# A change to a kernel

A Trainium2 kernel in Tile. Each change is traced through the code before it is run; then its result is given, and at the end why.

## The inputs

From the reference program:

~~~python
D_MODEL = 2048
BATCH = 1
SEQ = 256
DEPTH = 1
N_Q_HEADS = 32
N_KV_HEADS = 4
GROUP = N_Q_HEADS // N_KV_HEADS
HEAD_DIM = 64
ATTN_WIDTH = N_Q_HEADS * HEAD_DIM
KV_WIDTH = N_KV_HEADS * HEAD_DIM
WINDOW = 128
BLOCK = 128
NEG_INF = -1e30
N_BUCKETS = 32
MAX_DISTANCE = 128
LRU_WIDTH = D_MODEL
LRU_BLOCKS = 16
LRU_BLOCK_W = LRU_WIDTH // LRU_BLOCKS
CONV_WIDTH = 4
LRU_C = 8.0
D_FF = 4 * D_MODEL
EPS = 1e-6
IN_SPLITS = (LRU_WIDTH, LRU_WIDTH, ATTN_WIDTH, KV_WIDTH, KV_WIDTH, D_MODEL, D_MODEL)
IN_WIDTH = sum(IN_SPLITS)
DEPTH_2 = 2
HEAD_DIM_2 = 128
H_FOX = 6
H_DSA = 6
H_MEM = 4
D_FOX = H_FOX * HEAD_DIM_2
D_DSA = H_DSA * HEAD_DIM_2
D_MEMG = H_MEM * HEAD_DIM_2
D_MIX = D_FOX + D_DSA + D_MEMG
IDX_HEADS = 16
IDX_DIM = 64
INDEX_TOPK = 256
N_MEM = 256
Q_BLOCK = 128
ROPE_THETA = 10000.0
LN_EPS = 1e-5
ALPHA = (2 * DEPTH_2) ** 0.25
BETA = (8 * DEPTH_2) ** -0.25
NEG = -1e30
N_IN = sum(SPLITS)
_drawn_inputs = setup_inputs
def setup_inputs(seed=0):
    out = dict(first_inputs(seed))
    for name, value in second_inputs(seed + 1).items():
        if name != "x":
            out[name + "_2"] = value
    return out
def setup_inputs(seed=0):
    import zlib
    import numpy as np
    out = dict(_drawn_inputs(seed))
    spreads = {}
    factors = {'norm1_g': 8.0,
     'conv_b': 5.41,
     'lru_wa': 2.68,
     'lru_ba': 8.0,
     'lru_bx': 8.0,
     'attn_sinks': 8.0,
     'rel_bias': 3.42,
     'norm2_g': 5.761,
     'final_g': 2.689,
     'mem_2': 3.666,
     'b_forget_2': 40.752,
     'w_mem_kv_2': 3.523}
    for name, (base, spread) in spreads.items():
        noise = np.random.default_rng([zlib.crc32(name.encode()), seed]).standard_normal(out[name].shape)
        drawn = base * np.exp(spread * noise) if base else spread * noise
        out[name] = __import__('jax').numpy.asarray(drawn.astype(out[name].dtype))
    for name, factor in factors.items():
        out[name] = (out[name] * factor).astype(out[name].dtype)
    return out
~~~

## The kernel

This version passes the check below. Parts that the changes do not touch are left out, as marked.

~~~python
import math
from collections import deque
from contextlib import ExitStack
import numpy as np
import concourse.bass as bass
import concourse.tile as tile
from concourse import mybir
from concourse.masks import make_identity
F32 = mybir.dt.float32
F32R = mybir.dt.float32r
AF = mybir.ActivationFunctionType
OP = mybir.AluOpType
AX = mybir.AxisListType
P = 128
S = 256
# ... lines 16 to 20 left out
HALF = 4
T4 = 5
SEGS = [(0, 8), (8, 16)]
MODE_A = 3
RATE = 0.5
PE_WAIT = 8
SKEW = 32
ALPHA = 4.0 ** 0.25
GELU = math.sqrt(2.0 / math.pi)
V_NAMES = ["norm1_g", "conv_w0", "conv_w1", "conv_w2", "conv_w3", "conv_b", "lru_ba", "lru_bx",
           "lru_lambda", "norm2_g", "final_g", "ln_gain0", "ln_gain1", "ln_bias0", "ln_bias1"]
V_AT = {n: 16 * i for i, n in enumerate(V_NAMES)}
V_BADA = 16 * len(V_NAMES)
# ... lines 34 to 40 stand in the diff
BASE_2 = dict(fq=0, fk=768, fv=1536, fg=2304, f_logit=3072, dq=3078, dk=3846, dv=4614, dg=5382,
              iq=6150, ik=7174, iw=7238, mq=7254, mg=7766)
ORDER_1 = ([f"{a}{4 * g + i}" for g in range(4) for a in ("lx", "lg") for i in range(4)]
           + ["k0", "k1", "v0", "v1"] + [f"q{i}" for i in range(16)])
BASE_1 = dict(lx=0, lg=2048, q=4096, k=6144, v=6400, ga=6656, gb=8704)
class Unit:
    def __init__(self, src, rhs, evac, kc0=0, nk=KC, mode=2, load=None):
        self.rhs, self.evac, self.kc0, self.nk, self.mode = rhs, evac, kc0, nk, mode
        self.load = load or Load(src, nk)
        self.at = self.load.units * nk
        self.load.units += 1
        self.load.native = mode == 4
class Load:
    def __init__(self, src, nk):
        self.src, self.nk, self.units, self.raw, self.tag, self.done = src, nk, 0, None, "w", []
    @property
    def blocks(self):
        return self.units * self.nk
    @property
    def pieces(self):
        return 0 if self.native else (self.blocks + 7) // 8
class Job:
    def __init__(self, gen):
# ... lines 64 to 71 stand in the diff
    def __init__(self, ctx, tc, t, out, taps=None):
        self.tc, self.nc, self.t, self.out, self.taps = tc, tc.nc, t, out, taps or {}
        pool = lambda name, **kw: ctx.enter_context(tc.tile_pool(name=name, bufs=1, **kw))
        self.sb = pool("sb")
        self.pp = pool("pp", space=bass.MemoryType.PSUM)
        self.dr = pool("dr", space=bass.MemoryType.DRAM)
        self.entries = []
        self.conc = 2
        self.n = 0
    def tile(self, shape, tag, bufs, dtype=F32):
        self.n += 1
        return self.sb.tile(shape, dtype, tag=tag, name=f"{tag}_{self.n}", bufs=bufs)
    def one(self, shape, name, dtype=F32):
        return self.sb.tile(shape, dtype, tag=name, name=name, bufs=1)
    def b32(self, shape, dtype=F32):
        return self.tile(shape, "b32", 3, dtype)
    def pair(self):
        return self.b32([P, KC, 2 * S], F32R)
# ... lines 90 to 97 left out
    def bank(self):
        self.n += 1
        return self.pp.tile([P, 512], F32, tag="sd", name=f"sd_{self.n}", bufs=5)
# ... lines 101 to 109 left out
    def act(self, out, a, func, **kw):
        self.nc.scalar.activation(out, a, func, **kw)
    def split(self, dst, src):
        n = dst.shape[-1] // 2
        hi = dst[..., :n]
        self.act(hi, src, AF.Copy)
        self.tt(dst[..., n:], src, hi.bitcast(F32), OP.subtract)
    def vec(self, name):
        return self.vecs[:, V_AT[name]:V_AT[name] + 16]
    def tap(self, name, ap):
        if name in self.taps:
            self.nc.sync.dma_start(self.taps[name], ap)
# ... lines 122 to 128 stand in the diff
        self.entries.append(("G", (col, early)))
    def L(self, dst, src):
        self.entries.append(("L", (dst, src)))
    def X(self, fn, end=False):
        self.entries.append(("E" if end else "X", fn))
    def task(self, gen, first=False):
        self.tasks.insert(0 if first else len(self.tasks), Job(gen))
    def advance(self, pe, tasks=True):
        for job in self.evacs[::-1] + (self.tasks[:self.conc] if tasks else []):
            if (job.wants == "pe") == pe and (not pe or self.now >= job.after):
                job.step(self.now)
        self.evacs = [j for j in self.evacs if not j.over]
        self.tasks = [j for j in self.tasks if not j.over]
    def flush(self):
        while self.evacs:
            for job in self.evacs:
                job.step()
            self.evacs = [j for j in self.evacs if not j.over]
# ... lines 147 to 155 stand in the diff
        for i, (kind, e) in enumerate(self.entries):
            if kind == "W":
                new = [u.load for u in e if u.at == 0]
                loads += new
                conv += [(i, x, p) for p in range(2) for x in new if p < x.pieces]
            elif kind in "GL":
                loads.append((kind, e))
                if kind == "G":
                    conv.append((i, e, 0))
        tiles, pending = {}, deque()
        at = dict(load=0, conv=0, out=0, early=0, pieces=0)
        def load():
            while at["load"] < len(loads):
                e = loads[at["load"]]
                if isinstance(e, Load):
# ... lines 171 to 173 left out
                    e.raw = self.tile([P, D], "raw", RAW)
                    dst = e.raw[:, :e.blocks * P]
                    if e.units == 1:
                        self.nc.sync.dma_start(dst, e.src.rearrange("p k n -> p (k n)"))
                    else:
                        self.nc.sync.dma_start(dst.rearrange("p (u x) -> p u x", u=e.units),
                                               e.src.rearrange("u p k n -> p u (k n)"))
                elif e[0] == "L":
                    self.nc.sync.dma_start(e[1][0](), e[1][1])
                else:
                    col, early = e[1]
                    src = self.t["w_ada"][col]
                    if early:
# ... lines 187 to 189 left out
                        pair = self.tile([P, 1024], "wh", HALF), self.tile([P, 1024], "wl", HALF)
                        for n, x in enumerate(pair):
                            self.nc.sync.dma_start(x, src[:, n * 1024:(n + 1) * 1024])
                        tiles[e[1]] = pair
# ... lines 194 to 197 left out
                        tiles[e[1]] = self.tile([P, D], "raw", RAW)
                        self.nc.sync.dma_start(tiles[e[1]], src)
                at["load"] += 1
        def freed(what="out"):
            at[what] -= 1
            load()
        def product(e):
# ... lines 205 to 207 left out
            if early:
                w = self.sm(1)
                for n, (half, to) in enumerate(zip(x, (dst, w))):
# ... lines 211 to 216 left out
        def convert(until, pieces):
            while at["conv"] < len(conv):
# ... lines 219 to 227 left out
                if e.tag == "w":
                    if at["pieces"] >= pieces:
                        return
                    at["pieces"] += 1
                    wh, wl = self.tile([P, 1024], "wh", HALF, F32R), self.tile([P, 1024], "wl", HALF, F32R)
                else:
                    wh, wl = (self.tile([P, 1024], "t4", T4, F32R) for _ in range(2))
                at["conv"] += 1
                src = e.raw[:, p * 1024:min(p * 1024 + 1024, e.blocks * P)]
                n = src.shape[-1]
                self.act(wh[:, :n], src, AF.Copy)
                e.done.append((wh, wl))
                pending.append((e, p, src, wh[:, :n], wl[:, :n]))
        def settle(n=0):
            while len(pending) > n:
                e, p, src, wh, wl = pending.popleft()
                self.tt(wl, src, wh.bitcast(F32), OP.subtract)
                if p == e.pieces - 1:
                    freed()
        load()
        order = [i for i, (kind, e) in enumerate(self.entries) if kind == "W"]
        later = dict(zip(order, order[2:] + [1 << 30] * 2))
        used, credit = 0, 0
        for i, (kind, e) in enumerate(self.entries):
            if kind in "XE":
                def more():
                    settle()
                    convert(i, used + HALF)
                    settle()
                self.more = more
                if kind == "X":
                    more()
                else:
                    convert(i, 0)
                e()
                more()
            if kind != "W":
# ... lines 265 to 272 stand in the diff
            ps = self.mm(e)
            self.now += len(e) * e[0].nk
            for u in e:
                if u.mode == 4:
                    freed()
            nxt = next((k for k, _ in self.entries[i + 1:] if k in "WE"), "E")
            for n in range(2):
                credit += e[0].nk * len(e)
                self.advance(False, credit >= KC)
                credit -= KC * (credit >= KC)
                settle()
                convert(later[i], used + HALF + ((own * (n + 1) + 1) // 2 if nxt == "W" else 0))
            used += own
            for u, p in zip(e, ps):
                parts = [p[:, :S]] + ([p[:, S:]] if u.mode == 2 else [])
                self.evacs.append(Job(u.evac(parts)))
        self.drain()
# ... lines 290 to 298 stand in the diff
                first, last = k == 0, k == u.nk - 1
                if u.mode == 4:
                    mm(ps[:, :S], u.load.raw[:, k * P:(k + 1) * P], rhs, start=first, stop=last)
                    continue
                at = u.at + k
                wh, wl = (x[:, at % 8 * P:at % 8 * P + P] for x in u.load.done[at // 8])
                if u.mode == 2:
                    mm(ps, wh, rhs, start=first, stop=False)
                else:
                    mm(ps[:, :S], wh, rhs[:, :S], start=first, stop=False)
                    mm(ps[:, :S], wh, rhs[:, S:], start=False, stop=False)
                mm(ps[:, :S], wl, rhs[:, :S], start=False, stop=last)
        return out
    def total(self, parts, out=None):
        if len(parts) == 1:
            if out is None:
                return parts[0]
            self.act(out, parts[0], AF.Copy)
            return out
        t = self.t1()
        self.act(t, parts[1], AF.Copy)
# ... lines 320 to 323 left out
    def column_sums(self, accs):
        b = self.bank()
        last = len(accs[0]) - 1
        for n, acc in enumerate(accs):
            for qt in range(2):
                c = 2 * n + qt
                for m in range(last + 1):
                    self.nc.tensor.matmul(b[:, c:c + 1], acc[m][:, qt * P:(qt + 1) * P], self.ones[:, 0:1],
                                          start=m == 0, stop=m == last)
        return b
    def over_partitions(self, dst, col):
        for qt in range(2):
            self.nc.tensor.matmul(dst[:, qt * P:(qt + 1) * P], col[:, qt:qt + 1].to_broadcast([P, P]), self.ident,
                                  start=True, stop=True)
    def rsqrt(self, v, eps):
        w = self.sm(8)
        u, y, z = w[:, 0:2], w[:, 2:4], w[:, 4:6]
        self.ts(u, v, eps, OP.add)
        self.act(y, u, AF.Sqrt)
        self.nc.vector.reciprocal(y, y)
        self.tt(z, y, y, OP.mult)
        self.stt(z, u, -0.5, z, OP.mult, OP.mult)
        self.stt(y, z, 1.5, y, OP.add, OP.mult)
        return y
    def rms(self, acc):
        b = self.column_sums([acc])
        y = self.rsqrt(b[:, 0:2], 1e-6)
        r = self.bank()[:, :S]
        self.over_partitions(r, y)
        return r
    def warm_sqrt(self):
        self.act(self.zero2, self.zero, AF.Sqrt)
    def attend(self, seg, scores, bias, sink, values, done):
# ... lines 357 to 359 left out
        ss = [self.bank(), self.bank()]
        for j in range(2):
            for qt, keys, at in seg:
                scores(j, qt, keys, ss[j][:, at:at + keys])
# ... lines 364 to 367 left out
        for j in range(2):
            for qt, keys, at in seg:
                c = 2 * j + qt
                if bias is None:
                    nc.vector.tensor_reduce(mx[:, c:c + 1], ss[j][:, at:at + keys], axis=AX.X, op=OP.max)
# ... lines 373 to 397 left out
        for j in range(2):
            for qt, keys, at in seg:
# ... lines 400 to 403 left out
                else:
                    self.act(p, p, AF.Copy, scale=rec[:, c:c + 1])
        yield "pe"
        tps = []
        for j in range(2):
            tp = self.bank()
            cols = []
            for kt in range(2):
                for qt, keys, at in seg:
                    if kt * P < keys:
                        n = len(cols) * P
                        nc.tensor.transpose(tp[:, n:n + P], s[:, j, at + kt * P:at + (kt + 1) * P], self.ident)
                        cols.append((kt, qt))
            tps.append(tp)
        yield
        pt = s
        for j in range(2):
            self.act(pt[:, j, :width], tps[j][:, :width], AF.Copy)
        yield "pe"
        late = P if len(cols) == 3 else 0
        o = self.bank()
        for j in range(2):
            v, dst = values(j, o)
# ... lines 427 to 429 left out
        done(o)
    def start(self):
# ... lines 432 to 458 left out
        self.h = self.pair()
        self.kvmem = {}
        self.r1 = self.one([P, S], "r1")
# ... lines 462 to 464 left out
    def norm_x(self):
        yield
        q = [self.t1() for _ in range(2)]
        for kc in range(KC):
            self.act(q[kc % 2], self.x0[:, kc], AF.Square)
            if kc == 0:
                self.nc.vector.tensor_copy(self.r1, q[0])
            else:
                self.tt(self.r1, self.r1, q[kc % 2], OP.add)
# ... lines 474 to 476 left out
        b = self.column_sums([[self.r1]])
        yield
        y = self.rsqrt(b[:, 0:2], 1e-6)
        yield "pe"
        r = self.bank()
        self.over_partitions(r, y)
        yield
        self.act(self.r1, r[:, :S], AF.Copy)
        self.r1_ready = True
    def h_chunk(self, kc):
        m, b, g = self.mod, self.vecs[:, V_BADA:], self.vec("norm1_g")
        one = lambda x, at: x[:, at + kc:at + kc + 1]
        while not self.r1_ready:
# ... lines 490 to 496 left out
        self.tt(v, self.x0[:, kc], self.r1, OP.mult)
        yield
        self.act(v, v, AF.Identity, scale=w[:, 0:1], bias=one(m, 0))
        self.act(self.h[:, kc, :S], v, AF.Copy)
# ... lines 501 to 511 left out
    def small(self):
# ... lines 513 to 519 left out
        x, e, s, z, acc, l = (self.sm() for _ in range(6))
# ... lines 521 to 531 left out
        ps = self.bank()
# ... lines 533 to 548 left out
    def to_rows(self, vt, dst, c):
        yield "pe"
        b = self.bank()
# ... lines 552 to 554 left out
        self.act(dst[:, :, c:c + P], b[:, :S].rearrange("p (a b) -> p a b", a=2), AF.Copy)
    def mem_unit(self, l, i):
# ... lines 557 to 569 left out
        self.W(self.t["w_mem"][l, i], lambda: self.memx, evac, mode=4)
    def split_begin(self):
        self.part = self.b32([P, 32, S])
    def part_unit(self, name, seg, first, last, load):
        kind, n = name[:2], int(name[2:])
        part = lambda: self.part[:, n + 16 * (kind == "lg")]
        def evac(parts):
            yield
            v = parts[0]
            if first:
                self.act(part(), v, AF.Copy)
            elif not last:
                self.tt(part(), part(), v, OP.add)
            else:
                yield from (self.lx_done if kind == "lx" else self.lg_done)(n, part(), v)
        self.W(None, lambda: self.h, evac, kc0=seg[0], nk=seg[1] - seg[0], mode=3, load=load)
    def lx_done(self, n, a, b):
# ... lines 587 to 596 left out
        assert self.lru_at + 2 > n // 4
# ... lines 598 to 608 left out
    def lg_done(self, n, a, b):
        assert self.lru_at + 2 > n // 4
# ... lines 611 to 622 left out
    def lru_group(self, g):
        nc = self.nc
        while self.lru_at < g:
# ... lines 626 to 630 left out
        for _ in range(3):
            yield
        for i in range(0, 4, 2):
            yield "pe"
            bs = [self.bank(), self.bank()]
# ... lines 636 to 667 left out
        while self.gates_done[g] < 4:
# ... lines 669 to 672 left out
        if g == 3:
            yield
            self.rec = self.pair()
            for n in range(0, 16, 2):
                yield
                self.split(self.rec[:, n:n + 2], self.part[:, n:n + 2])
            self.lru_over = True
    def k_unit(self, n):
        def evac(parts):
# ... lines 682 to 688 left out
            for j in range(2):
                for d in range(2):
                    self.act(self.kd[64 * d:64 * d + 64, 2 * n + j], k[64 * j:64 * j + 64], AF.Copy)
# ... lines 692 to 698 left out
    def q_unit(self, n):
        def evac(parts):
            yield
            if n == 0:
                self.q = self.b16([P, KC, S])
                self.attp = None
                self.attended = []
            q = yield from self.total(parts)
            yield
            self.act(self.q[:, n], q, AF.Copy, scale=0.125)
            self.task(self.local_attention(n))
        return evac
    def local_attention(self, n):
# ... lines 712 to 721 left out
        def scores(j, qt, keys, out):
            r = slice(64 * j, 64 * j + 64)
            nc.tensor.matmul(out, self.q[r, n, qt * P:(qt + 1) * P], self.kd[r, g, :keys], start=True, stop=True)
        def values(j, o):
            return lambda kt: self.va[:, kt, 64 * g:64 * g + 64], o[64 * j:64 * j + 64, :S]
        def done(o):
            if self.attp is None:
                self.act(self.q[:, n], o[:, :S], AF.Copy)
                self.attended.append(n)
            else:
                self.split(self.attp[:, n], o[:, :S])
        yield from self.attend([(0, P, 0), (1, S, P)], scores, lambda j, qt, keys: bt[:, j, S - keys:],
                               (self.sinks[:, 2 * n:2 * n + 2], self.sinks[:, 32 + 2 * n:34 + 2 * n]), values, done)
    def block1(self):
# ... lines 736 to 738 left out
        done = [0]
        def g(n, early=False):
            for _ in range(n):
                if gs:
                    self.G(gs.popleft(), early)
                    if len(gs) % 2 == 0:
                        kc = done[0]
                        done[0] += 1
                        self.X(lambda kc=kc: self.task(self.h_chunk(kc)))
        for n in range(16):
            self.mem_unit(*mem[n])
            if n == 1:
                self.L(lambda: self.x0, t["xT"])
                self.X(lambda: (self.task(self.norm_x()), self.task(self.small())))
            elif n > 1:
                g(1 + (n % 4 == 3), True)
        self.X(self.flush)
# ... lines 756 to 758 left out
        self.X(self.split_begin)
        unit = dict(k=self.k_unit, v=self.v_unit, q=self.q_unit)
        def whole(name):
            self.W(t["w_in"][ORDER_1.index(name)], lambda: self.h, unit[name[0]](int(name[1:])), mode=3)
        rest = deque(range(32, 96))
        owed = [0.0]
        def some(rate):
            owed[0] += rate
            while owed[0] >= 1 and rest:
                owed[0] -= 1
                self.G(rest.popleft())
        for si, (k0, k1) in enumerate(cuts):
            while done[0] < k1:
                g(1)
            self.X(self.drain)
            first, last = si == 0, si == len(cuts) - 1
            need = 2 * (cuts[si + 1][1] - done[0]) if not last else 0
            group = 16 // (k1 - k0)
            for n, name in enumerate(lg):
# ... lines 778 to 781 left out
                if not last and (n + 1) * need // 32 > n * need // 32:
                    g((n + 1) * need // 32 - n * need // 32)
# ... lines 784 to 810 left out
        def yb_evac(n):
            def evac(parts):
                yield
                if n == 0:
                    self.mg = self.pair()
# ... lines 816 to 820 left out
                self.act(self.mg[:, n, :S], m, AF.Copy)
                yield
                self.tt(self.mg[:, n, S:], m, self.mg[:, n, :S].bitcast(F32), OP.subtract)
# ... lines 824 to 827 left out
                if n == 14:
                    self.warm_sqrt()
                x = self.x[:, n]
                for p in parts:
                    self.stt(x, p, self.gate1[:, n:n + 1], x, OP.mult, OP.add)
                yield from self.squares(n)
            return evac
        for n in range(16):
            some(RATE)
            self.W(t["w_in"][len(ORDER_1) + n], lambda: self.h, ga_evac(n), mode=MODE_A)
        def lru_ready():
            self.flush()
# ... lines 840 to 848 stand in the diff
            self.W(t["w_lru_out"][n], lambda: self.rec, ya_evac(n), mode=MODE_A)
        def att_pair():
            self.tap("rec", self.rec[:, :, :S].bitcast(F32))
            self.attp = self.pair()
            done = list(self.attended)
            def convert():
                for n in done:
                    self.split(self.attp[:, n], self.q[:, n])
                    yield
            self.task(convert())
        self.X(self.flush)
        self.X(att_pair)
        for n in range(16):
            some(RATE)
            self.W(t["w_in"][len(ORDER_1) + 16 + n], lambda: self.h, gb_evac(n), mode=MODE_A)
        def att_ready():
            self.drain()
            self.x = self.b16([P, KC, S])
            self.nc.scalar.dma_start(self.x, t["xT"])
        self.X(att_ready)
        for n in range(16):
            some(RATE)
            self.W(t["w_attn_out"][n], lambda: self.attp, yb_evac(n), mode=MODE_A)
        def merged_ready():
            self.flush()
            self.tap("att", self.attp[:, :, :S].bitcast(F32))
            self.tap("merged", self.mg[:, :, :S].bitcast(F32))
# ... lines 876 to 879 left out
        self.X(merged_ready)
        for n in range(16):
            some(RATE)
            self.W(t["w_out"][n], lambda: self.mg, wo_evac(n), mode=MODE_A)
        def norm2():
            self.flush()
# ... lines 886 to 889 left out
            r = self.rms([self.r1, self.sq])
            self.h = self.pair()
# ... lines 892 to 896 left out
            def affine(kc, v):
# ... lines 898 to 901 left out
                self.act(self.h[:, kc, :S], v, AF.Copy)
# ... lines 903 to 905 left out
        while len(rest) > 16:
            self.G(rest.popleft())
        self.X(norm2, end=True)
        hid = {}
        h = lambda: self.h
        def f1_evac(c, n):
            def evac(parts):
                yield
                if n == 0:
                    hid[c] = self.pair()
# ... lines 916 to 922 left out
                self.act(hid[c][:, n, :S], r, AF.Copy)
# ... lines 924 to 926 left out
        def f2_evac(c, n):
            def evac(parts):
                yield
                x = self.x[:, n]
                for p in parts:
                    self.stt(x, p, self.gate2[:, n:n + 1], x, OP.mult, OP.add)
                if c == 3:
                    yield
                    if n == 0:
                        self.xp = self.pair()
                    self.act(self.xs[:, n], x, AF.Identity, scale=self.vec("final_g")[:, n:n + 1], bias=self.zero)
                    yield from self.squares(n)
                    yield
                    self.split(self.xp[:, n], self.xs[:, n])
            return evac
        def ff1(c):
            units = [(t["w_ff1"][16 * c + n], h, f1_evac(c, n)) for n in range(16)]
            if c == 0:
                self.K([Unit(*u) for u in units[:2]])
                units = units[2:]
            for u in units:
                some(0.55)
                self.W(*u)
        def ff2(c):
            for n in range(16):
                self.W(t["w_ff2"][c, n], lambda: hid[c], f2_evac(c, n))
        def gate2():
            self.load_cons()
            self.gate2 = self.one([P, 16], "gate2")
            self.tt(self.gate2, self.mod[:, 80:96], self.vecs[:, V_BADA + 80:V_BADA + 96], OP.add)
            self.xs = self.b16([P, KC, S])
        ff1(0)
        ff1(1)
        while rest:
            self.G(rest.popleft())
        self.X(gate2)
# ... lines 963 to 967 left out
        self.X(self.flush)
        ff2(3)
    def squares(self, n):
        x = self.x[:, n]
        if n == 0:
            self.act(self.r1, x, AF.Square)
# ... lines 974 to 976 left out
        if n == 15:
            self.sq = q
            return
        yield
        self.tt(self.r1, self.r1, q, OP.add)
    def rope(self, out, v, c, s, scale=None):
        w = self.t1()
        k = {} if scale is None else dict(scale=scale)
        self.act(w[:64], v[64:], AF.Copy, **k)
        self.act(w[64:], v[:64], AF.Copy, **k)
        if scale is None:
            self.tt(out, v, c, OP.mult)
        else:
            self.stt(out, v, scale, c, OP.mult, OP.mult)
        yield
        self.tt(w, w, s, OP.mult)
        self.tt(out, out, w, OP.add)
    def load_cons(self):
        cons = self.tile([P, 1542], "blk", 1)
        self.nc.scalar.dma_start(cons, self.t["cons"])
        at = lambda c, n=S: cons[:, c:c + n]
        self.mask, self.rc, self.rs, self.ic, self.isn = (at(c) for c in (C_MASK, C_RC, C_RS, C_IC, C_IS))
# ... lines 999 to 1013 stand in the diff
                            self.tt(self.x[:, m], self.x[:, m], self.r1, OP.mult)
                    self.tap("xb2", self.x)
                self.task(residual())
            a, b, w = self.b32([P, 8192]), self.b32([P, 8192]), self.b16([P, 4096])
            rows = lambda x, at, n: x[:, at * S:(at + n) * S].rearrange("p (a b) -> p a b", a=n)
            L.update(dq=rows(a, 0, 6), dk=rows(a, 6, 6), kmem=rows(a, 12, 4), iq=rows(a, 16, 8),
                     fq=rows(a, 16, 6), fk=rows(a, 22, 6), mq=rows(a, 28, 4))
            two = lambda at, n: b[:, at:at + 2 * n].rearrange("p (a b) -> p a b", a=2)
            L.update(dv=two(0, 768), fv=two(1536, 768), vmem=two(3072, 512), y=rows(b, 16, 16))
            L.update(kpad=w[:, 0:512].rearrange("p (a b) -> p a b", a=2), sc=w[:, 512:896], sel=w[:, 896:1280],
                     wi=w[:, 1280:1312], cl=w[:, 1536:1792], cr=w[:, 1792:2048],
                     rel=[w[:, 2048:2560], w[:, 2560:3072]], csh=w[:, 3072:3328], s12=w[:, 3328:3840],
                     s4=w[:, 3840:4096])
            nc.scalar.dma_start(L["kmem"], self.kvm[l, 0].rearrange("p (a b) -> p a b", a=4))
            nc.scalar.dma_start(L["vmem"], self.kvm[l, 1].rearrange("p (a b) -> p a b", a=2))
            for x in (L["kpad"], L["cl"], L["cr"]):
                nc.gpsimd.memset(x, 0.0)
            nc.gpsimd.memset(L["cl"][32:38], 1.0)
            nc.gpsimd.memset(L["cr"][0:6], 1.0)
        self.X(begin)
# ... lines 1034 to 1039 stand in the diff
                else:
                    self.stt(out, v, scale, self.r1, OP.mult, OP.mult)
                return out
            if scale is None:
                return (yield from self.total(parts, self.t1() if out is None else out))
            v = yield from self.total(parts)
            self.ts(out, v, scale, OP.mult)
            return out
        def misc_evac(parts):
            yield
            v = yield from whole(parts)
            k, w = self.t1(), self.t1()
            yield
            self.act(w[0:32], v[32:64], AF.Copy)
            self.act(w[32:64], v[0:32], AF.Copy)
            u, z = L["rel"][0][:, :S], L["rel"][0][:, S:]
            self.act(u[0:16], v[96:112], AF.Copy, scale=0.25)
            self.act(z[0:6], v[64:70], AF.Copy)
# ... lines 1058 to 1064 left out
            b = self.bank()
# ... lines 1066 to 1068 left out
            for d in range(2):
                self.act(L["kpad"][32 * d:32 * d + 32, d], k[0:32], AF.Copy)
                self.act(L["kpad"][64 + 32 * d:96 + 32 * d, d], k[32:64], AF.Copy)
            nc.vector.tensor_copy(L["wi"], b[:, :32])
        def forget(z):
# ... lines 1074 to 1082 left out
            nc.gpsimd.memset(q, 1.0)
            yield
            nc.vector.tensor_tensor_scan(L["cl"][0:6], q, z, 0.0, OP.mult, OP.add)
            yield
            self.act(L["cr"][32:38], L["cl"][0:6], AF.Copy, scale=-1.0)
        def index():
            for i in range(8):
                yield "pe"
                bs = []
                for qt in range(2):
                    keys = (qt + 1) * P
                    b = self.bank()
                    o = b[:, :2 * keys].rearrange("p (a b) -> p a b", a=2)
# ... lines 1096 to 1101 stand in the diff
                    self.act(L["rel"][qt][:, :2 * keys], bs[qt][:, :2 * keys], AF.Relu, scale=0.125)
                yield
                for qt in range(2):
                    keys, at = (qt + 1) * P, qt * P
                    for d in range(2):
                        w = L["wi"][:, 16 * qt + 2 * i + d:16 * qt + 2 * i + d + 1]
                        base = self.mask[:, S - keys:] if i == 0 and d == 0 else L["sc"][:, at:at + keys]
                        self.stt(L["sc"][:, at:at + keys], L["rel"][qt][:, d * keys:(d + 1) * keys], w, base,
                                 OP.mult, OP.add)
            for r in range(8):
                for at, keys in ((0, P), (P, S)):
                    m = self.sm(8)
                    nc.vector.max(m, L["sc"][:, at:at + keys])
                    nc.vector.match_replace(L["sc"][:, at:at + keys], m, L["sc"][:, at:at + keys], LOW)
                yield
            self.ts(L["sel"], L["sc"], LOW, OP.is_equal, 1.0, OP.subtract)
            for at, keys in ((0, P), (P, S)):
                self.stt(L["sel"][:, at:at + keys], L["sel"][:, at:at + keys], -BIG, self.mask[:, S - keys:],
                         OP.mult, OP.add)
            L["indexed"] = True
        causal = [(0, P, 0), (1, S, P)]
        def heads(q, k, v, h, y):
            def scores(j, qt, keys, out):
                nc.tensor.matmul(out, L[q][:, h + j, qt * P:(qt + 1) * P], L[k][:, h + j, :keys],
                                 start=True, stop=True)
            def values(j, o):
# ... lines 1128 to 1145 stand in the diff
                self.ts(r, L["cr"], self.delta[:, h + j:h + j + 1], OP.mult)
                rh.append(r)
            def scores(j, qt, keys, out):
                nc.tensor.matmul(out, L["fq"][:, h + j, qt * P:(qt + 1) * P], L["fk"][:, h + j, :keys],
                                 start=True, stop=False)
                nc.tensor.matmul(out, L["cl"][:, qt * P:(qt + 1) * P], rh[j][:, :keys], start=False, stop=True)
            yield from self.attend(causal, scores, lambda j, qt, keys: self.mask[:, S - keys:], None, values, done)
        scale = P ** -0.5
        def evac(kind, n):
            def iq(parts):
                yield
                v = yield from whole(parts)
                yield
                yield from self.rope(L["iq"][:, n], v, self.ic, self.isn)
                if n == 7:
                    self.task(index())
            def dq(parts):
                yield
                v = yield from whole(parts)
                yield
                yield from self.rope(L["dq"][:, n], v, self.rc, self.rs, scale)
            def dk(parts):
                yield
                v = yield from whole(parts)
                yield
                yield from self.rope(L["dk"][:, n], v, self.rc, self.rs)
            def v(parts):
                yield
                x = yield from whole(parts)
                yield from self.to_rows(x, L[kind], n * P)
                if n % 2:
# ... lines 1177 to 1191 stand in the diff
                self.act(th, g, AF.Tanh, scale=0.5)
                yield
# ... lines 1194 to 1226 stand in the diff
        def sums(n):
            d = self.x[:, n]
            if n == 15:
                self.sq = self.t1()
                self.act(self.sq, d, AF.Square)
            elif n:
                self.tt(L["s12"][:, :S], L["s12"][:, :S], d, OP.add)
                q = self.t1()
                self.act(q, d, AF.Square)
                yield
                self.tt(L["s12"][:, S:], L["s12"][:, S:], q, OP.add)
            else:
                self.act(L["s12"][:, :S], d, AF.Copy)
                self.act(L["s12"][:, S:], d, AF.Square)
        def first_sums():
# ... lines 1242 to 1246 left out
            b = self.bank()
            nc.tensor.matmul(b[:, :S], self.ones, s4, start=True, stop=True)
            yield
            self.act(L["csh"], b[:, :S], AF.Copy, scale=4.0)
# ... lines 1251 to 1254 left out
        def o_evac(n):
            def evac(parts):
                yield
                if n == 14:
                    self.warm_sqrt()
                z = self.x[:, n]
                self.stt(z, z, ALPHA, parts[0], OP.mult, OP.add)
                for p in parts[1:]:
                    self.tt(z, z, p, OP.add)
                if n == 3:
                    yield from first_sums()
                    L["shift"] = True
                if n > 3:
                    while "shift" not in L:
                        yield
                    self.tt(z, z, L["csh"], OP.subtract)
                    yield
# ... lines 1272 to 1279 stand in the diff
            b = self.column_sums([[s1, self.x[:, 15]], [s2, self.sq]])
            w = self.sm()
            m, v = w[:, 0:2], w[:, 2:4]
            nc.vector.tensor_copy(m, b[:, 0:2])
            self.tt(v, m, m, OP.mult)
            self.tt(v, b[:, 2:4], v, OP.subtract)
            y = self.rsqrt(v, 1e-5)
            mr = self.bank()
            self.over_partitions(mr[:, :S], m)
            self.over_partitions(mr[:, S:], y)
            x, self.x = self.x, self.b16([P, KC, S])
            if l == 0:
                self.xp = self.pair()
# ... lines 1293 to 1299 left out
            def affine(n, u):
                self.act(self.x[:, n], u, AF.Identity, scale=gain[:, n:n + 1], bias=bias[:, n:n + 1])
                if l == 0:
                    self.act(self.xp[:, n, :S], self.x[:, n], AF.Copy)
                elif n % 4 == 3:
# ... lines 1305 to 1311 left out
        self.X(norm, end=True)
def body(tc, t, out, taps=None, blocks=2):
    with ExitStack() as ctx:
# ... lines 1315 to 1318 left out
        if blocks > 1:
# ... lines 1320 to 1322 left out
def tiled(w):
    k, n = w.shape
    return np.ascontiguousarray(w.reshape(k // P, P, n // P, P).transpose(2, 1, 0, 3))
# ... lines 1326 to 1357 left out
def columns_2(w):
    n = []
    for name in ORDER_2:
        kind = name.rstrip("0123456789")
        if kind == "misc":
# ... lines 1363 to 1366 left out
        else:
            c = BASE_2[kind] + P * int(name[len(kind):]) + np.arange(P)
            if kind == "iq":
                c = c.reshape(2, 2, 32).transpose(1, 0, 2).reshape(-1)
        n.append(c)
# ... lines 1372 to 1375 left out
def layout(i):
# ... lines 1377 to 1381 left out
        a["conv_b"][0], a["lru_ba"][0], a["lru_bx"][0], a["lru_lambda"][0], a["norm2_g"][0], a["final_g"],
        a["ln_gain_2"][0], a["ln_gain_2"][1], a["ln_bias_2"][0], a["ln_bias_2"][1]]
    out = dict(
        xT=feat(a["x"][0]), memT=feat(a["mem_2"][0]), c=a["c"][0],
        w_ada=np.ascontiguousarray(a["w_ada"][0].T).reshape(96, P, D),
        vecs=np.ascontiguousarray(np.concatenate([col(v) for v in vecs] + [a["b_ada"][0].reshape(96, P).T], axis=1)),
        cons=constants(), hot=np.concatenate([buckets(), a["rel_bias"]], axis=1),
        sinks=a["attn_sinks"][0], b_forget=np.ascontiguousarray(a["b_forget_2"].T),
        w_in=tiled(a["w_in"][0][:, cols1]),
        lru_w=np.ascontiguousarray(np.stack([a["lru_wa"][0], a["lru_wx"][0]], axis=2)),
        w_lru_out=tiled(a["w_lru_out"][0]), w_attn_out=tiled(a["w_attn_out"][0]), w_out=tiled(a["w_out"][0]),
        w_ff1=tiled(a["w_ff1"][0]),
# ... lines 1394 to 1400 stand in the diff
    import concourse.bacc as bacc
    from concourse.bass_utils import run_bass_kernel_spmd
    nc = bacc.Bacc("TRN2", target_bir_lowering=False, num_devices=1, dynamic_dma_scratch_size=1024)
    arrays = {f"in_{k}": v for k, v in layout(inputs).items()}
    t = {k[3:]: nc.dram_tensor(k, v.shape, F32, kind="ExternalInput").ap() for k, v in arrays.items()}
    out = nc.dram_tensor("out", (D, S), F32, kind="ExternalOutput").ap()
    with tile.TileContext(nc) as tc:
        body(tc, t, out)
    r = run_bass_kernel_spmd(nc, [arrays], core_ids=[0])
    return np.ascontiguousarray(r.results[0]["out"].T)[None]
~~~

## The check

Each version is built for the chip and then run in the instruction-level simulator with its race detector on. The run must end, and the outputs must be finite and agree with the reference within bounds. A version can fail by a data race, a semaphore race, a deadlock, NaN or inf, wrong values, a read of memory that it has not written, or a refusal by the build. The simulator fills memory that was never written with NaN and refuses most reads of bytes that still belong to an earlier tile. Tile gives a tile its slot at its first write; tiles of one tag take their slots in the order in which the code first writes them, while other ready work may be reordered; a deadlock over slots is found when the kernel is built.

## Change 1, to the kernel above

~~~diff
--- before.py
+++ after.py
@@ -34,7 +34,7 @@
 V_W = V_BADA + 96
 C_MASK, C_RC, C_RS, C_IC, C_IS, C_KS, C_DELTA = 0, 256, 512, 768, 1024, 1280, 1536
 C_W = 1542
-ORDER_2 = (["misc"] + [f"iq{i}" for i in range(8)] + [f"mq{i}" for i in range(4)]
+ORDER_2 = (["misc"] + [f"mq{i}" for i in range(4)] + [f"iq{i}" for i in range(8)]
            + [f"dq{i}" for i in range(6)] + [f"dk{i}" for i in range(6)] + [f"dv{i}" for i in range(6)]
            + [f"fq{i}" for i in range(6)] + [f"fk{i}" for i in range(6)] + [f"fv{i}" for i in range(6)]
            + [f"dg{i}" for i in range(6)] + [f"mg{i}" for i in range(4)] + [f"fg{i}" for i in range(6)])
@@ -64,8 +64,9 @@
         self.gen, self.wants, self.over, self.after = gen, None, False, 0
     def step(self, now=0):
         try:
-            self.wants = next(self.gen)
-            self.after = now + PE_WAIT
+            wants = next(self.gen)
+            self.wants = wants and "pe"
+            self.after = now + PE_WAIT * (wants == "pe")
         except StopIteration:
             self.over = True
 class Net:
@@ -122,7 +123,7 @@
     def W(self, *a, **k):
         self.entries.append(("W", [Unit(*a, **k)]))
     def K(self, units):
-        for u in units[1:]:
+        for u in units[1:2]:
             u.load.tag = "t4"
         self.entries.append(("W", units))
     def G(self, col, early=False):
@@ -147,9 +148,11 @@
     def drain(self, n=0):
         self.flush()
         while len(self.tasks) > n:
-            for job in self.tasks[:self.conc]:
-                job.step()
-            self.tasks = [j for j in self.tasks if not j.over]
+            self.step_tasks()
+    def step_tasks(self):
+        for job in self.tasks[:self.conc]:
+            job.step()
+        self.tasks = [j for j in self.tasks if not j.over]
     def run(self):
         self.evacs, self.tasks, self.now = [], [], 0
         loads, conv = [], []
@@ -265,8 +268,13 @@
                 continue
             u = e[0]
             end = u.at + u.nk
-            need = 0 if u.mode == 4 else (end + 7) // 8 - u.at // 8
-            own = 0 if u.mode == 4 else u.load.pieces - u.at // 8 if end == u.load.blocks else end // 8 - u.at // 8
+            if u.mode == 4:
+                need = own = 0
+            elif len(e) > 1:
+                need = own = sum(u.load.pieces for u in e if u.load.tag == "w")
+            else:
+                need = (end + 7) // 8 - u.at // 8
+                own = u.load.pieces - u.at // 8 if end == u.load.blocks else end // 8 - u.at // 8
             convert(i, used + need)
             settle(max(0, at["pieces"] - used - need))
             self.advance(True)
@@ -290,9 +298,9 @@
     def mm(self, units):
         mm = self.nc.tensor.matmul
         out = []
-        for u in units:
+        for n, u in enumerate(units):
             self.n += 1
-            out.append(self.pp.tile([P, 512], F32, tag="mm", name=f"mm_{self.n}", bufs=3))
+            out.append(self.bank() if n == 2 else self.pp.tile([P, 512], F32, tag="mm", name=f"mm_{self.n}", bufs=3))
         for k in range(units[0].nk):
             for u, ps in zip(units, out):
                 rhs = u.rhs()[:, u.kc0 + k]
@@ -840,9 +848,7 @@
             self.lru_over = getattr(self, "lru_over", False)
             self.tap("h", self.h[:, :, :S].bitcast(F32))
             while not self.lru_over:
-                for job in self.tasks[:self.conc]:
-                    job.step()
-                self.tasks = [j for j in self.tasks if not j.over]
+                self.step_tasks()
         self.X(lru_ready)
         for n in range(16):
             some(RATE)
@@ -999,15 +1005,23 @@
         self.ks, self.delta = at(C_KS), at(C_DELTA, 6)
     def layer(self, l):
         nc, t = self.nc, self.t
-        L = {}
+        L = dict(attended=set(), gated=set())
         def begin():
             if l == 0:
                 self.flush()
                 self.tap("x2", self.x)
                 self.x = self.xs
-                r = self.rms([self.r1, self.sq])
-                self.act(self.r1, r, AF.Copy)
                 def residual():
+                    yield "now"
+                    b = self.column_sums([[self.r1, self.sq]])
+                    yield
+                    y = self.rsqrt(b[:, 0:2], 1e-6)
+                    yield "now"
+                    r = self.bank()
+                    self.over_partitions(r, y)
+                    yield
+                    self.act(self.r1, r[:, :S], AF.Copy)
+                    L["r1"] = True
                     for n in range(0, 16, 4):
                         yield
                         for m in range(n, n + 4):
@@ -1034,6 +1048,8 @@
         def whole(parts, out=None, scale=None):
             if l == 0:
                 v = yield from self.total(parts, self.t1())
+                while "r1" not in L:
+                    yield
                 out = v if out is None else out
                 if scale is None:
                     self.tt(out, v, self.r1, OP.mult)
@@ -1096,6 +1112,7 @@
                     nc.tensor.matmul(o, L["iq"][:, i, qt * P:(qt + 1) * P], L["kpad"][:, :, :keys],
                                      start=True, stop=True)
                     bs.append(b)
+                L["iq_used"] = i + 1
                 yield
                 for qt in range(2):
                     keys = (qt + 1) * P
@@ -1128,18 +1145,19 @@
                 return lambda kt: L[v][:, kt, (h + j) * P:(h + j + 1) * P], o[:, j * S:(j + 1) * S]
             def done(o):
                 self.act(L["y"][:, y + h:y + h + 2], o.rearrange("p (a b) -> p a b", a=2), AF.Copy)
+                L["attended"] |= {y + h, y + h + 1}
             return scores, values, done
         def dsa(h):
-            scores, values, done = heads("dq", "dk", "dv", h, 6)
+            scores, values, done = heads("dq", "dk", "dv", h, 0)
             while "indexed" not in L:
                 yield
             yield from self.attend(causal, scores, lambda j, qt, keys: L["sel"][:, qt * P:qt * P + keys],
                                    None, values, done)
         def mem(h):
-            scores, values, done = heads("mq", "kmem", "vmem", h, 12)
+            scores, values, done = heads("mq", "kmem", "vmem", h, 6)
             yield from self.attend([(0, S, 0), (1, S, S)], scores, None, None, values, done)
         def fox(h):
-            _, values, done = heads("fq", "fk", "fv", h, 0)
+            _, values, done = heads("fq", "fk", "fv", h, 10)
             rh = []
             for j in range(2):
                 r = self.t1()
@@ -1177,15 +1195,18 @@
                     self.task((dsa if kind == "dv" else fox)(n - 1))
             def fk(parts):
                 yield
+                assert L["iq_used"] > min(n + 6, 7)
                 yield from whole(parts, L["fk"][:, n])
             def q(parts):
                 yield
+                assert kind == "mq" or L["iq_used"] > n
                 yield from whole(parts, L[kind][:, n], scale)
                 if kind == "mq" and n % 2:
                     self.task(mem(n - 1))
             def gate(parts):
                 yield
-                at = n + dict(fg=0, dg=6, mg=12)[kind]
+                at = n + dict(dg=0, mg=6, fg=10)[kind]
+                assert at in L["attended"]
                 g = yield from whole(parts)
                 th = self.t1()
                 yield
@@ -1194,33 +1215,34 @@
                 y = L["y"][:, at]
                 self.stt(g, th, 1.0, g, OP.add, OP.mult)
                 self.stt(y, g, 0.5, y, OP.mult, OP.mult)
-                if kind == "fg":
-                    yield
-                    self.split(L["yp"][:, at], y)
+                L["gated"].add(at)
             return dict(misc=misc_evac, iq=iq, dq=dq, dk=dk, dv=v, fv=v, fk=fk, fq=q, mq=q, dg=gate, mg=gate,
                         fg=gate)[kind]
         def pairs():
-            for n in range(6, 16):
+            L["yp"] = self.pair()
+            for n in range(16):
+                while n not in L["gated"]:
+                    yield
                 self.split(L["yp"][:, n], L["y"][:, n])
-                yield
+                if n < 10:
+                    yield
         def before_fg():
-            self.drain()
-            L["yp"] = self.pair()
+            while len(L["attended"]) < 16:
+                self.step_tasks()
             self.task(pairs())
         units = []
         for i, name in enumerate(ORDER_2):
             kind = name.rstrip("0123456789")
             unit = (t["w_in_2"][l, i], lambda: self.xp, evac(kind, int(name[len(kind):] or 0)))
+            mode = 3 if name in ("fg3", "fg4", "fg5") else 2
             if name == "fg0":
                 self.X(before_fg)
-            elif name in ("dq0", "fq0", "dg0"):
-                self.X(self.flush)
             if l == 1 and i < 2:
                 units.append(Unit(*unit))
                 if i == 1:
                     self.K(units)
             else:
-                self.W(*unit)
+                self.W(*unit, mode=mode)
         def after():
             self.drain()
             self.tap(f"ycat{l}", L["y"])
@@ -1272,8 +1294,10 @@
                     yield from sums(n)
             return evac
         self.X(after)
-        for n in range(16):
-            self.W(t["w_out_2"][l, n], lambda: L["yp"], o_evac(n))
+        units = [Unit(t["w_out_2"][l, n], lambda: L["yp"], o_evac(n), mode=2 if n < 14 else 3) for n in range(16)]
+        self.K(units[:2])
+        for u in units[2:]:
+            self.K([u])
         def norm():
             self.flush()
             s1, s2 = L["s12"][:, :S], L["s12"][:, S:]
@@ -1394,7 +1418,7 @@
         w_ff2=np.stack([tiled(a["w_ff2"][0][D * c:D * c + D]) for c in range(4)]),
         w_mem=np.stack([tiled(a["w_mem_kv_2"][l]) for l in range(2)]),
         w_in_2=np.stack([tiled(columns_2(a["w_in_2"][l])) for l in range(2)]),
-        w_out_2=np.stack([tiled(a["w_out_2"][l]) for l in range(2)]),
+        w_out_2=np.stack([tiled(np.roll(a["w_out_2"][l], -768, axis=0)) for l in range(2)]),
     )
     return out
 def kernel(**inputs):
~~~

### Trace

1. The hunks in order.
 - `ORDER_2`: mq goes before iq.
 - `Job.step`: a truthy yield becomes "pe", and only "pe" keeps the delay.
 - `K`: tags `units[1:2]` with "t4".
 - `drain` and `lru_ready`: share `step_tasks`.
 - `run`: new need/own sum for paired entries.
 - `mm`: a third unit would take a "sd" bank.
 - `begin`: the layer 0 RMS moves into task `residual`, and `whole` waits for `L["r1"]`.
 - `index`: sets `iq_used`; asserts added in `fk` and `q`.
 - y rows are renumbered dsa 0-5, mem 6-9, fox 10-15.
 - `pairs`, `before_fg`: yp is made and split in a task; three flushes are removed.
 - Mode 3 for fg3-fg5 and w_out 14-15; w_out 0 and 1 are paired.
 - Host: `w_out_2` is rolled by -768.

2. Renumbering. The old order was fox 768 rows, dsa 768, mem 512. `np.roll(..., -768, axis=0)` brings row 768 to row 0, giving dsa 0-767, mem 768-1279, fox 1280-2047. In chunks of 128 these are 0-5, 6-9 and 10-15, matching `heads(..., 0)`, `6`, `10` and `dict(dg=0, mg=6, fg=10)`. The input columns follow `ORDER_2` by name through `columns_2`. The values agree.

3. Pair accounting. A Load with 16 blocks has 2 pieces. For a pair only the "w" load is counted, so need = own = 2; the old formula gave 16//8 - 0 = 2 as well. A single-unit K list takes the else branch. `units[1:2]` is empty for one unit, so no stray t4 tag. No entry has three units (`units[:2]`, or `[u]`), so `n == 2` never occurs and the PSUM sum stays 5 + 3 banks.

4. Could the w_out pair's t4 tiles starve attention? The second unit converts into 2 pieces × 2 = 4 of 5 t4 slots. `later = dict(zip(order, order[2:] ...))` lets that start after fg4's product at the earliest, if the left-out head of `convert` honours `until`. By then `before_fg` has looped `while len(L["attended"]) < 16`, and `done(o)` is the last act of each attention. So no attention tile is requested behind the four held ones, and the pair's matmuls release them.

5. Could `whole` wait for ever on "r1"? `begin` flushes before it queues the task.
 - W misc: `advance(False)` steps `residual` to "now", with after = now.
 - W mq0: `advance(True)` emits the column sums; `advance(False)` emits rsqrt and reaches the second "now".
 - W mq1: the broadcast matmuls; then the act into r1 and `L["r1"] = True`.
 The misc evac is appended after its own W, so it waits about a unit with its v already copied out of PSUM by `total`. No flush stands between. `self.sq` is read at mq0's `advance(True)`, before the first evac step that takes a new t1. The bank order r1 read, then r1 overwritten, is a tracked dependency on the same tile. This wait terminates.

6. `rms([self.r1, self.sq])` called `column_sums([acc])`; the task passes `[[self.r1, self.sq]]`, the same nesting, hence the same columns 0:2. x is multiplied by r1 in the task and first used by `o_evac`, behind `after`'s drain.

7. Removed flushes: can fq or fk overwrite iq before `index` reads it? fq n shares row 16+n with iq n; fk 0 and 1 share rows 22 and 23 with iq 6 and 7. The asserts demand `iq_used > n` and `> min(n + 6, 7)`, which are exactly those rows. Do they hold? `index` starts after iq7. Each W gives one "pe" step and two others (credit grows 16 per half, reaching KC), so one i per unit: about 9 or 10 units. The eight `max` rounds go two per unit, about 4 more. fq0 comes 18 units after iq7. The mem tasks ahead of it began at mq1 and mq3, eight or more units before iq7, and occupy two task slots for a handful of units. The margin is good. mq short-circuits before the key is looked up.

8. Gate asserts. dg0 is another 18 units after fq0. Three dsa tasks, two at a time, are queued ahead of fox; with `indexed` near dv1 they need perhaps a dozen units. mem finished earlier. For fg, `before_fg` guarantees membership. The attend body is partly left out, so the step counts are estimates, yet they sit well inside 18.

9. Can `before_fg` spin? It steps tasks but not evacs. fox(4) is queued by fv5's evac, and ten dg/mg units of advances lie between, ample for `to_rows`. dsa waiting on "indexed" stands behind `index`, which is among the first two tasks. The loop ends.

10. yp's slot. Tag b32 has 3: xp, a, b are live, and yp needs a's slot. Every reader of a (iq, dq, dk, kmem, mq, fq, fk) is emitted by the time all sixteen rows are attended. The gates still pending touch b's y and xp only. yp's first write is emitted later in `pairs`, so its release does not hang on anything behind it.

11. `pairs` reads y[n] only after `L["gated"].add(at)`, which follows the final stt. In `after`, `drain` flushes the gates, then runs `pairs` to its end; only then does the w_out pair read `L["yp"]`. The name exists and all 16 chunks are split.

12. The pair 0/1 evacs run newest first (`self.evacs[::-1]`). Does chunk 1 add into s12 before chunk 0 seeds it? `yield from sums(n)` is indented under `if n > 3`; chunks 0 to 3 enter through `first_sums`, run by chunk 3, two units after the pair. At W2's two advances both evacs read their parts, so W3's mm tile finds a released slot among 3. Order 1 before 0 touches separate x rows.

13. Mode 3: hi, lo and wl products accumulate in `ps[:, :S]`, one start and a stop at the end; parts has one element. `total` with an out copies it, and `for p in parts[1:]` does nothing. The same three products are summed as in mode 2.

14. Layer 1's opening pair is now misc and mq0. mq0 needs no misc result. kpad and wi from misc are read by `index` twelve units later; `forget` uses rel[0] well before `index` rewrites it.

15. Weighing. No printed line lets a read pass its writer, and each new wait has a producer that gets stepped. The riskiest access is fq and fk overwriting iq rows without the flush, closed by the `iq_used` asserts and the tracked dependencies. Residual risk is in the left-out slot counts and an assert missing its timing. The forecast is that the version passes.

Verdict before the run: it passes the check (chance of passing: 87 in 100).

### Result

The version passed the check.

## Why change 1 passed

A near version deadlocked:

~~~text
DeadlockException: Deadlock detected!
Tile mm_1345_10503 (needed by I-10504, InstMatmult from kernel.py::314) is waiting for a slot of tag 'mm' of pool 'pp' (bufs=3); all of that tag's slots are held by mm_1332_10385, mm_1333_10386, mm_1334_10387.
Tile wh_1347_10540 (needed by I-10542, InstActivation from kernel.py::112) is waiting for a slot of tag 'wh' of pool 'sb' (bufs=4); all of that tag's slots are held by wh_1335_10484, wh_1337_10487, wh_1341_10497, wh_1343_10500.
Tile raw_1359_10594 (needed by I-10595, InstDMACopy from kernel.py::180) is waiting for a slot of tag 'raw' of pool 'sb' (bufs=3); all of that tag's slots are held by raw_1339_10491, raw_1340_10495, raw_1346_10538.
[cut]
~~~

From that version to this one:

~~~diff
--- before.py
+++ after.py
@@ -299,7 +299,7 @@
         mm = self.nc.tensor.matmul
         out = []
-        for u in units:
+        for n, u in enumerate(units):
             self.n += 1
-            out.append(self.pp.tile([P, 512], F32, tag="mm", name=f"mm_{self.n}", bufs=3))
+            out.append(self.bank() if n == 2 else self.pp.tile([P, 512], F32, tag="mm", name=f"mm_{self.n}", bufs=3))
         for k in range(units[0].nk):
             for u, ps in zip(units, out):
@@ -949,6 +949,6 @@
             units = [(t["w_ff1"][16 * c + n], h, f1_evac(c, n)) for n in range(16)]
             if c == 0:
-                self.K([Unit(*u) for u in units[:3]])
-                units = units[3:]
+                self.K([Unit(*u) for u in units[:2]])
+                units = units[2:]
             for u in units:
                 some(0.55)
@@ -1238,9 +1238,7 @@
             if name == "fg0":
                 self.X(before_fg)
-            elif name in ("dq0", "fq0", "dg0"):
-                self.X(self.flush)
-            if l == 1 and i < 3:
+            if l == 1 and i < 2:
                 units.append(Unit(*unit))
-                if i == 2:
+                if i == 1:
                     self.K(units)
             else:
~~~

The place to break was the three-slot "mm" tag. In `run`, `self.advance(True)` and `self.mm(e)` come before the two `self.advance(False, ...)` calls, and a new evac Job has `wants` None. So the next entry's PSUM tile is first written before any evac of the previous entry reads its own.

A three-unit entry fills all three slots. The near version shows this: `mm_1345_10503` waits while the consecutively numbered `mm_1332`, `mm_1333` and `mm_1334` hold the tag. The `wh` and `raw` waits likely follow from the stalled product; the message is cut, so the whole cycle is not printed. Whether the triple was `units[:3]` in `ff1` or `i < 3` in layer 1 is not shown either.

This version groups only two: `units[:2]`, `i < 2`, and `self.K(units[:2])` for the output projection. The next unit takes the third slot, and for the output projection its two advances let the pair's evacs read. For `o_evac` the first step reaches `yield` and the second reads `parts[0]`. The `self.bank() if n == 2` branch would move a third tile off "mm", but no entry reaches it. The three-slot count comes from the code; the deadlock comes from the message.

On a chip. No chip run of this version is shown, and a pass in the simulator leaves that open.

The trace in hindsight. The forecast was right. Step 12 decided it for the new pair: "W3's mm tile finds a released slot among 3". Recounted: two pair tiles plus W2's make three, and two evac steps precede W3. Step 3's "no entry has three units" is also true, but neither step said that three would stall, and the other pairs' slots were not traced.

Step 7 is false in "fq0 comes 18 units after iq7": six dq, six dk and six dv lie between, so it is the 19th. That slip alone adds one unit to the margin.

Step 7 is also false in "so one i per unit: about 9 or 10 units". When `index` yields "pe" in an `advance(False)`, `after` becomes `now + PE_WAIT`, and the next unit's `advance(True)` runs before `self.now` grows, so the job is passed over until the unit after. Each i takes two units, about 16 for the eight. Step 8's "`indexed` near dv1" falls with it: dv1 is the 14th unit after iq7, and the eight `max` rounds still follow the 16. The margins in steps 7 and 8 were therefore smaller than the trace said.

Steps 4, 7, 8 and 12 lean on left-out lines of `convert`, `attend` and `first_sums`. The result settles that the asserts held, `before_fg` ended and `yp` got its slot in this build.

To carry over. When a change groups several matmul units into one entry, count the group's PSUM tiles plus the next entry's first tile against the tag's `bufs`, and find whether the evacs that read the group are emitted before or after that next tile's first write.
